# A change to a kernel

A Trainium2 kernel in raw Bass. Each change is traced through the code before it is run; then its result is given, and at the end why.

## The inputs

From the reference program:

~~~python
D_MODEL = 2048
BATCH = 1
SEQ = 256
DEPTH = 1
MEM_LEN = 256
RWKV_HEADS = 16
RWKV_HEAD_DIM = 64
RWKV_WIDTH = RWKV_HEADS * RWKV_HEAD_DIM
ATT_Q_HEADS = 16
ATT_KV_HEADS = 4
ATT_HEAD_DIM = 64
ATT_WIDTH = ATT_Q_HEADS * ATT_HEAD_DIM
ATT_KV_WIDTH = ATT_KV_HEADS * ATT_HEAD_DIM
MIX_WIDTH = RWKV_WIDTH + ATT_WIDTH
WINDOW = 128
BLOCK = 128
DECAY_RANK = 96
ICLR_RANK = 96
VRES_RANK = 64
GATE_RANK = 256
GN_EPS = 64e-5
RWKV_COLS = 3 * RWKV_WIDTH + 2 * DECAY_RANK + 2 * ICLR_RANK + GATE_RANK
IN_COLS = RWKV_COLS + ATT_WIDTH + 2 * ATT_KV_WIDTH
N_BUCKETS = 32
MAX_DISTANCE = 128
XATT_HEADS = 4
XATT_HEAD_DIM = 128
XATT_WIDTH = XATT_HEADS * XATT_HEAD_DIM
N_GROUPS = 4
EXPERTS_PER_GROUP = 8
TOP_K = 2
D_EXPERT = 512
EPS = 1e-6
NEG_INF = -1e30
kernel_name = "hymba_rwkv7_swa_hmoe_encoder"
~~~

The reference program's inputs, by name, type and shape:

~~~text
x: float32 [1, 256, 2048]
mem: float32 [1, 256, 2048]
w_in: float32 [1, 2048, 5248]
shift_prev: float32 [1, 3712]
shift_next: float32 [1, 3712]
decay_w0: float32 [1, 2, 1024]
decay_w2: float32 [1, 2, 96, 1024]
iclr_a0: float32 [1, 2, 1024]
iclr_a2: float32 [1, 2, 96, 1024]
gate_w2: float32 [1, 256, 1024]
vres_v0: float32 [0, 1024]
vres_w1: float32 [0, 1024, 64]
vres_w2: float32 [0, 64, 1024]
k_k: float32 [1, 1024]
k_a: float32 [1, 1024]
r_k: float32 [1, 1024]
ln_x_gain: float32 [1, 1024]
ln_x_bias: float32 [1, 1024]
att_sink: float32 [1, 16]
att_out_gain: float32 [1, 1024]
rel_bias_table: float32 [32, 16]
w_out: float32 [1, 2048, 2048]
norm_mix: float32 [1, 2048]
norm_xatt: float32 [1, 2048]
mem_norm: float32 [1, 2048]
xatt_wq: float32 [1, 2048, 512]
xatt_wk: float32 [1, 2048, 512]
xatt_wv: float32 [1, 2048, 512]
xatt_wo: float32 [1, 512, 2048]
norm_moe: float32 [1, 2048]
router_coarse_w: float32 [1, 2048, 4]
router_coarse_b: float32 [1, 4]
router_fine_w: float32 [1, 2048, 32]
router_fine_b: float32 [1, 4, 8]
expert_w_gate: float32 [1, 4, 8, 2048, 512]
expert_w_up: float32 [1, 4, 8, 2048, 512]
expert_w_down: float32 [1, 4, 8, 512, 2048]
final_norm: float32 [2048]
~~~

## The kernel

This version passes the check below. Parts that the changes do not touch are left out, as marked.

~~~python
import math
from contextlib import ExitStack
import numpy as np
import concourse.bass as bass
from concourse import mybir
F32 = mybir.dt.float32
I32 = mybir.dt.int32
ALU = mybir.AluOpType
ACT = mybir.ActivationFunctionType
AX = mybir.AxisListType
ds = bass.ds
P = 128
D, T, TB = 2048, 256, 2
KD = D // P
C = 1024
CT = C // P
DR = 96
# ... lines 18 to 22 left out
NE, NG, EPG, F = 32, 4, 8, 512
# ... lines 24 to 28 left out
SLOT = KD * F
ID, BO, MK, SM, SU, ON, IO, TV, LT, HB, TH, IC = 0, 128, 256, 512, 768, 896, 1024, 1088, 1092, 1156, 1157, 1161
NCST = 1225
P_MIX, P_XATT, P_MEM, P_MOE, P_SP, P_SN = 0, 16, 32, 48, 64, 94
# ... lines 33 to 53 left out
    large = 8 + (np.log(np.maximum(n, 8).astype(np.float32) / np.float32(8))
                 / np.float32(math.log(16.0)) * np.float32(8)).astype(np.int32)
    bucket = np.where(r > 0, 16, 0) + np.where(n < 8, n, np.minimum(large, 15))
    onehot = (bucket[None, :] == np.arange(32)[:, None]).astype(np.float32)
    band = np.where(n <= P, 0.0, -1e30).astype(np.float32)[None, :].repeat(AH, 0)
    return {"cst": c, "bucket": onehot, "band": np.ascontiguousarray(band)}
class Chain:
    def __init__(self, eng, sem):
        self.eng, self.sem, self.base, self.n = eng, sem, 0, 0
    def add(self, ins):
        ins.then_inc(self.sem, 1)
        self.n += 1
    def sync(self):
        self.eng.wait_ge(self.sem, self.base + self.n)
    def link(self, ins):
        self.add(ins)
        self.sync()
    def enter(self, i, per):
        self.before = self.base + self.n
        self.base, self.n = self.before + i * per, 0
    def leave_as(self, per):
        assert self.n == per, (self.n, per)
    def after_passes(self):
        self.base, self.n, self.sem = 0, 0, self.fresh
    def leave(self, per, times):
        assert self.n == per, (self.n, per)
        self.base, self.n = self.before + per * times, 0
def encoder(nc, a, out):
    with ExitStack() as ctx:
        def sb(name, shape, dt=F32):
            return ctx.enter_context(nc.sbuf_tensor(name, shape, dt))
        def sem(name):
            return ctx.enter_context(nc.semaphore(name))
        ring = sb("ring", [P, 3, SLOT])
        wide = sb("wide", [P, SLOT])
        hnT = wide[:, 0:SLOT // 2].rearrange("p (c t) -> p c t", t=T)
        tokA = sb("tokA", [P, TB, D])
        rest = sb("rest", [P, 40 * T])
        rkv = rest[:, 0:24 * T].rearrange("p (c t) -> p c t", t=T)
        aa = rest[:, 24 * T:40 * T].rearrange("p (z c t) -> p z c t", z=2, t=T)
        sw = wide[:, SLOT // 2:SLOT].rearrange("p (z c t) -> p z c t", z=2, t=T)
        gg = sb("gg", [P, CT, T])
        tmp = sb("tmp", [P, 2064])
        cst = sb("cst_sb", [P, NCST])
        prm = sb("prm", [P, 208])
        dprm = sb("dprm", [P, 40])
        st = sb("st", [P, 64])
        exps = sb("exps", [P, 32])
        warm = sb("warm", [P, 1])[:]
        ps = ctx.enter_context(nc.psum_tensor("ps", [P, 8, 512], F32))
        ident = cst[:, ID:ID + P]
        tokB = sw[:].rearrange("p z c t -> p z (c t)")
        ringf = ring[:].rearrange("p s n -> p (s n)")
        tokAf = tokA[:].rearrange("p b d -> p (b d)")
        rkvf = rest[:, 0:24 * T]
        def slot_k(s, n=F):
            return ring[:, s, 0:KD * n].rearrange("p (k n) -> p k n", n=n)
        def slot_d(s):
            return ring[:, s, :].rearrange("p (k n) -> p k n", n=D)
        lw = rkvf[:, 0:3 * C].rearrange("p (j c) -> p j c", j=3)
        gw2 = rkvf[:, 4096:6144].rearrange("p (k c) -> p k c", k=2)
        lact = tmp[:, 0:1536].rearrange("p (i t) -> p i t", t=T)
        raw = tmp[:, 1536:2052].rearrange("p (i t) -> p i t", t=T + 2)
        qT = tokAf[:, 0:2048].rearrange("p (i t) -> p i t", t=T)
        kx = tokAf[:, 2048:3072].rearrange("p (g e t) -> p g e t", g=2, e=2)
# ... lines 119 to 124 stand in the diff
        probT = late[:, 2560:3584].rearrange("p (i e b q) -> p i e b q", i=2, e=2, b=2)
        yaT = hnT[:, CT:KD, :]
        Vtok = hnT[:, 0:CT, :].rearrange("p c t -> p (c t)").rearrange("p (b n) -> p b n", b=2)
        relw = late[0:AH, 3584:4096]
        bucket = late[0:32, 4096:4608]
        band = late[0:AH, 4608:5120]
        relT = late[0:32, 5120:5136]
        negm = late[:, 5136:5168].rearrange("p (b h) -> p b h", b=2)
        den = late[:, 5168:5200].rearrange("p (b h) -> p b h", b=2)
        skt = late[:, 5200:5232].rearrange("p (b h) -> p b h", b=2)
        sinkb = late[:, 5232:5248]
        yajunk = late[:, 0:2048].rearrange("p (b c) -> p b c", b=2)
        ya = late[:, 5632:7680].rearrange("p (b c) -> p b c", b=2)
        sht_late = late[:, 7680:8192].rearrange("p (i t) -> p i t", t=T)
        early = ring[:, 1, :]
        GG = early[:, 0:2048].rearrange("p (g e i m t) -> p g e i m t", g=4, e=2, i=2, m=2)
        GB, GK = GG[:, :, :, 0], GG[:, :, :, 1]
        XB = early[:, 2048:3072].rearrange("p (g e n) -> p g e n", g=4, e=2)
        X = early[:, 3072:4096].rearrange("p (g m e n) -> p g m e n", g=4, m=2, e=2)
        PRN = [early[:, o:o + 1536].rearrange("p (g e k n) -> p g e k n", g=4, e=2, k=3) for o in (4096, 5632)]
        TT = early[:, 7168:7424].rearrange("p (g n) -> p g n", g=4)
        AR = late[:, 0:1024].rearrange("p (z m t) -> p z m t", z=2, m=2)
        BT = late[:, 1024:1536].rearrange("p (z t) -> p z t", z=2)
        KT = late[:, 1536:2048].rearrange("p (z t) -> p z t", z=2)
        BKh = late[:, 2048:3072].rearrange("p (m z t) -> p m z t", m=2, z=2)
        NB = late[:, 3072:4608].rearrange("p (g n) -> p g n", g=4)
        SS = late[:, 5120:5376].rearrange("p (z i n) -> p z i n", z=2, i=2)
        RH = late[:, 7680:8192].rearrange("p (g t) -> p g t", g=4)
        nrm_ = tmp[:, 0:5 * T].rearrange("p (i t) -> p i t", t=T)
        Yp, DEV, VAR, DSQ, BNS = (nrm_[:, i] for i in range(5))
        ew = tokAf[:, 0:4096].rearrange("p (i t) -> p i t", t=T)
        (KKR, SQ, CS0, CS1, Q0, Q1, QA, E_R0, E_B0, E_A0, E_R1, E_B1, E_A1, KD0, KD1, BON) = range(16)
        memtok = rest[:, 24 * T:40 * T].rearrange("p (z c) -> p z c", z=2)
        memT = rkv[:, 0:16, :]
        kxT = rkv[:, 16:20, :]
        vx = rkvf[:, 20 * T:24 * T].rearrange("p (b n) -> p b n", b=2)
        qxT = gg[:, 0:4, :]
        oT = gg[:, 4:8, :]
        xp = tmp[:, 0:2048].rearrange("p (h b m) -> p h b m", h=4, b=2)
        xpT = sw[:, 0].rearrange("p (h b) t -> p h b t", b=2)
        gain_fin = memtok[:, 1, :]
        wr = cst[:, BO:BO + KD * NR].rearrange("p (k n) -> p k n", k=KD)
        rb = cst[:, BO + 576:BO + 576 + NR]
        gain_moe = cst[:, BO + 612:BO + 612 + KD]
        rt = tmp[:, 640:1400]
        xg = wide[:, 0:2048]
        xT = wide[:, 2048:4096].rearrange("p (k c) -> p k c", c=2 * CAP)
        ysb = wide[:, 4096:5120]
        aside = wide[:, 5120:SLOT]
        gained = wide[:, 2048:4096].rearrange("p (b d) -> p b d", b=2)
        row_junk = tmp[:, 1536:1536 + F]
        rows_junk = aside[:, 0:4 * F].rearrange("p (i n) -> p i n", n=F)
        ggf = gg[:].rearrange("p c t -> p (c t)")
        sil, hg, hgT = ggf[:, 0:T], ggf[:, T:2 * T], ggf[:, 2 * T:3 * T]
        OH = ggf[:, 3 * T:3 * T + 4 * CAP].rearrange("p (b e c) -> p b e c", b=2, e=2)
        OHT = ggf[:, 4 * T:6 * T].rearrange("p (e t) -> p e t", e=2)
        tab = tmp[:, 1400:1400 + 3 * NE].rearrange("p (j v) -> p j v", v=3)
        sqp = st[:, 40:48]
        sidx = sb("sidx", [P, 1], I32)
        nblk = sb("nblk", [P, 1], I32)
        def last_duo(d):
            return isinstance(d, int) and d == NE // 2 - 1
        def fin_part(b, h, n):
            o = D // 2 * n + F * h
            return tokA[:, b, o:o + F]
        wrel = nc.dram_tensor("wrel", (AH, 512), F32)
        h_dram = nc.dram_tensor("h_dram", (T, D), F32)
        FIN = ((0, 0, 0), (0, 0, 1), (0, 1, 0), (0, 1, 1), (1, 0, 0), (1, 0, 1), (1, 1, 0), (1, 1, 1))
        COMB_BANK = ((0, 2), (3, 1), (0, 2), (3, 1))
        PREV_BANK = ((2, 3), (5, 7), (2, 3), (5, 7))
        LAST_BANK = ((6, 7), (0, 2), (3, 1), (4, 5))
        w_in = a["w_in"].rearrange("(k p) n -> p k n", p=P)
        w_out = a["w_out"].rearrange("(k p) n -> p k n", p=P)
        RC = 3 * C
        RA = RC + 640
        stream = [(w_in[:, :, RC:RC + 384], 384), (w_in[:, :, RC + 384:RC + 640], 256), (w_in[:, :, RA + C:RA + C + F], F)]
        stream += [(w_in[:, :, RA + F * n:RA + F * n + F], F) for n in range(2)]
        stream += [(w_in[:, :, F * n:F * n + F], F) for n in range(6)]
        stream += [(w_out[:, :, F * n:F * n + F], F) for n in range(4)]
        stream += [(a[n].rearrange("(k p) n -> p k n", p=P), F) for n in ("xatt_wk", "xatt_wv", "xatt_wq")]
        stream += [(a["xatt_wo"].rearrange("(k p) n -> p k n", p=P), D)]
        where = [0, 1, 2] + [(n + 1) % 2 for n in range(3, 11)] + [(n + 1) % 3 for n in range(11, 19)]
        uses = [where[:n + 1].count(where[n]) for n in range(19)]
        static = [where.count(s) for s in range(3)]
        pieces = [8 if n in (3, 4) else 1 for n in range(19)]
        arrived = [16 * sum(pieces[m] for m in range(n + 1) if where[m] == where[n]) for n in range(19)]
        begun = [max(arrived[n] for n in range(19) if where[n] == s) for s in range(3)]
        L_OUT, L_K, L_V, L_Q, L_O = 11, 15, 16, 17, 18
        landed = [sem(f"landed{s}") for s in range(3)]
        used = [sem(f"used{s}") for s in range(3)]
        names = """x_in0 x_in1 first_var first_std first_hn cst_in par_in par_in_pool lora_in rel_in wrel_out bias_in0 bias_in1 x2_in mem_in gain_in route_in
        gathered h_out landed_b up_rest dn_lo dn_hi out_done zeroed prm_tr prm_ok dve_chain dve_chain2 act_chain
        sq_done var_done std_done rw_nrm rw_vare rw_std hn_done hn_tr hn_ev_a hn_ev_v tile_mm tile_ev tile_sh lora_act
        lora_mm lora_ev v_tr v_ev rel_mm rel_ok sc_mm sc_sum sc_max pr_done pt_tr pt_ev o_mm ya_done ya_sq ya_hn
        ya_tr ya_ev rw_sq rw_n2 rw_bonus_in rw_bon rw_q rw_exp rw_prep rw_n2e rw_y0e rw_gram rw_mask rw_gnow rw_v0 rw_sums rw_pv rw_kv rw_x0
        rw_x0ev rw_pt rw_pte rw_rh rw_tte rw_r1 rw_xf rw_xe rw_y0 rw_s rw_se rw_ys rw_yp
        rw_mu rw_dsq rw_var rw_out op_mm op_add xk_mm xk_ev xs_mm xs_max xs_exp xs_p xs_tr xs_trev xo_mm xo_ev
        xw_mm xw_add r_wr r_rows r_tr r_ev r_evv r_mm r_m r_pos r_posok r_oh r_ohv r_tab r_tabok r_cnt r_cntv
        m_gate m_sil m_up m_hg m_tr m_xe m_htr m_hT m_dn m_ya m_yv r_oht r_ohtok r_vals r_pick fin_a comb added w_part gate_rest fin_o pool_step""".split()
        S = {n: sem(n) for n in names}
        PLACE = (ring[:, 2, :], ring[:, 0, :], rest[:, 0:SLOT], ring[:, 1, :])
        PLACE_SEM = (landed[2], landed[0], S["landed_b"], landed[1])
        PLACE_BASE = (begun[2], begun[0], 0, begun[1])
        KA = (SLOT - 5120) // F
        def in_k(m):
            return PLACE[m % 4].rearrange("p (k n) -> p k n", n=F)
        def in_d(m):
            return PLACE[m % 4].rearrange("p (k n) -> p k n", n=D)
        block = ctx.enter_context(nc.Block())
        def rows(eng, part, done="par_in"):
            def by(v, n):
# ... lines 236 to 250 stand in the diff
            for b in range(TB):
                sp.dma_start(tokA[:, b], xv[:, b]).then_inc(S[f"x_in{b}"], 16)
            rows(sp, 1)
            for n in range(19):
                s = where[n]
                src, w = stream[n]
                dst = slot_d(s) if w == D else slot_k(s, w)
                if uses[n] > 1:
                    sp.wait_ge(used[s], uses[n] - 1)
                if n == 2:
                    for q, name in ((0, "decay_w2"), (64, "iclr_a2")):
                        sp.dma_start(lw[q:q + 64], a[name].rearrange("z (i j) c -> (z i) j c", j=3)).then_inc(S["lora_in"], 16)
                    sp.dma_start(gw2, a["gate_w2"].rearrange("(k p) c -> p k c", p=P)).then_inc(S["lora_in"], 16)
                    sp.wait_ge(S["prm_tr"], 1)
                if n == 12:
                    sp.wait_ge(S["rw_yp"], CT)
                if n in (3, 4):
                    for j in range(4):
                        d = dst[:, :, P * j:P * j + P].rearrange("p k (e n) -> p k e n", e=2)
                        v = src.rearrange("p k (e j n) -> p k e j n", e=2, j=4)[:, :, :, j, :]
                        for e in range(2):
                            sp.dma_start(d[:, :, e], v[:, :, e]).then_inc(landed[s], 16)
                else:
                    sp.dma_start(dst, src).then_inc(landed[s], 16)
            def gate_up(m, name, e):
                sp.dma_start(PLACE[m % 4], a[name][ds(e, 1)].rearrange("o (p k) n -> p (o k n)", p=P)).then_inc(PLACE_SEM[m % 4], 16)
            def down(m, e):
                dst = PLACE[m % 4].rearrange("p (h x) -> p h x", h=2)
                src = a["wd"][ds(e, 1)].rearrange("o (h p c) n -> p (o h) (c n)", h=2, p=P)
                sp.dma_start(dst, src).then_inc(PLACE_SEM[m % 4], 16)
            def columns(name, e):
                return a[name][e].rearrange("(p k) n -> p (k n)", p=P)
            def put_aside():
                sp.dma_start(aside, columns("wu", 1)[:, F * (KD - KA):SLOT]).then_inc(S["up_rest"], 16)
            def quad(q, j0, begins=False, ends=False):
                for r in range(4):
                    j, m = j0 + r, 3 * r
                    sp.wait_ge(S["m_dn"], 2 * j - 1)
                    gate_up(m, "wg", 4 * q + r)
                    sp.wait_ge(S["m_gate"], j + 1)
                    if begins and r == 1:
                        n = F * (KD - KA)
                        sp.dma_start(PLACE[0][:, 0:n], columns("wu", 1)[:, 0:n]).then_inc(PLACE_SEM[0], 16)
                        put_aside()
                    elif ends and r == 3:
                        for h, done in ((0, PLACE_SEM[2]), (1, S["up_rest"])):
                            c = slice(SLOT // 2 * h, SLOT // 2 * h + SLOT // 2)
                            sp.dma_start(PLACE[2][:, c], columns("wu", NE - 1)[:, c]).then_inc(done, 16)
                    else:
                        gate_up(m + 1, "wu", 4 * q + r)
                    sp.wait_ge(S["m_up"], j + 1)
                    if ends and r == 3:
                        last = a["wd"][NE - 1].rearrange("(h p c) n -> p h c n", h=2, p=P)
                        for n, h, done in ((0, 0, PLACE_SEM[3]), (0, 1, S["dn_lo"]), (1, 0, S["dn_hi"]), (1, 1, S["dn_hi"])):
                            c = slice(D // 2 * n, D // 2 * n + D // 2)
                            sp.dma_start(in_d(3)[:, 2 * h:2 * h + 2, c], last[:, h, :, c]).then_inc(done, 16)
                    else:
                        down(m + 2, 4 * q + r)
            sp.wait_ge(used[2], static[2])
            gate_up(0, "wg", 0)
            sp.wait_ge(used[0], static[0])
            gate_up(1, "wu", 0)
            sp.wait_ge(S["xo_mm"], XH)
            down(2, 0)
            for q in range(4):
                dst = PLACE[3].rearrange("p (k q n) -> p k q n", q=4, n=F)[:, :, q]
                src = a["wg"][1].rearrange("(p k q) n -> p k q n", p=P, q=4)[:, :, q]
                sp.wait_ge(S["xw_mm"], 2 * q + 2)
                sp.dma_start(dst, src).then_inc(S["gate_rest"] if q < 3 else PLACE_SEM[3], 16)
# ... lines 320 to 328 left out
            for part, k0, k1 in ((1, 0, 4), (2, 4, 8), (3, 8, KD - KA)):
# ... lines 330 to 364 left out
            for b in range(TB):
                for n, done in ((0, "fin_a"), (1, "fin_o")):
                    q = slice(D // 2 * n, D // 2 * n + D // 2)
                    sp.wait_ge(S[done], 2 * b + 2)
# ... lines 369 to 371 left out
        def _(pool):
            pool.memset(warm, 1.0)
            pool.memset(praw[:, :, :], 0.0).then_inc(S["zeroed"], 1)
# ... lines 375 to 381 left out
            for dst, src in ((bucket, a["bucket"]), (relT, a["rel_bias_table"]), (band, a["band"])):
                pool.dma_start(dst, src).then_inc(S["rel_in"], 16)
# ... lines 384 to 409 left out
            for n in range(8):
                q, b = n // 2, n % 2
                pool.wait_ge(S["xw_add"], n + 1)
                pool.tensor_copy(tokB[:, b, :].rearrange("p (k q) -> p k q", k=KD)[:, :, 32 * q:32 * q + 32],
                                 tokA[:, b, F * q:F * q + F].rearrange("p (q k) -> p k q", k=KD)).then_inc(S["r_rows"], 1)
# ... lines 415 to 438 left out
        NORMS = [(tokA, tokB, tokB, hnT, P_MIX), (memtok, tokB, memtok, memT, P_MEM),
# ... lines 440 to 443 left out
        def _(act):
# ... lines 445 to 457 left out
            def turned(n):
                dst, g = NORMS[n][3], NORMS[n][4]
                for k in range(2, KD, 4):
                    act.wait_ge(S["hn_tr"], KD // 2 * n + k // 2 + 1)
                    for c in (k, k + 1):
                        src = ps[:, k // 2, T * (c % 2):T * (c % 2) + T]
                        ins = A(dst[:, c, :], src, ACT.Copy, scale=prm[:, g + c:g + c + 1])
                    ins.then_inc(S["hn_ev_a"], 1)
# ... lines 466 to 470 left out
            act.wait_ge(S["prm_ok"], 1)
# ... lines 472 to 477 left out
            def lora_out(c):
                act.wait_ge(S["lora_mm"], c + 1)
                for z in range(2):
                    A(sw[:, z, c, :], ps[:, 2 + z, 0:T], ACT.Sigmoid, bias=prm[:, P_W0 + 8 * z + c:P_W0 + 8 * z + c + 1])
                    A(aa[:, z, c, :], ps[:, 4 + z, 0:T], ACT.Sigmoid, bias=prm[:, P_A0 + 8 * z + c:P_A0 + 8 * z + c + 1])
# ... lines 483 to 555 left out
            for c in range(CT):
                act.wait_ge(S["ya_tr"], c // 2 * 2 + 2)
                A(yaT[:, c, :], ps[:, 2 + c // 2, T * (c % 2):T * (c % 2) + T], ACT.Copy,
                  scale=prm[:, P_AG + c:P_AG + c + 1]).then_inc(S["ya_ev"], 1)
# ... lines 560 to 713 left out
                        act.wait_ge(S["comb"], 4 * j + 4)
                        act.wait_ge(S["m_dn"], 2 * j + 3)
                        A(ysb[:, F:2 * F], ps[:, 5, :], ACT.Copy).then_inc(S["m_yv"], 1)
                    if i == 0:
                        turned_rows(j, b * (NE // 2) + d)
                job(0, 0, first=True)
                job(0, 1)
                with act.Fori(1, NE // 2 - 1) as d:
                    job(d, 0)
                    job(d, 1)
                job(NE // 2 - 1, 0)
                job(NE // 2 - 1, 1, last=True)
            for i, (n, t, h) in enumerate(FIN):
                if i < 4:
                    continue
                act.wait_ge(S["added"], blocks * (8 * NE) + (i + 1))
                square(i, n, t, h).then_inc(S["sq_done"], 1)
                if i == 6:
                    act.wait_ge(S["var_done"], 6)
                    A(stat(5, 2)[:, 0:1], stat(5, 1)[:, 0:1], ACT.Sqrt).then_inc(S["std_done"], 1)
            act.wait_ge(S["var_done"], 7)
            A(stat(5, 2)[:, 1:2], stat(5, 1)[:, 1:2], ACT.Sqrt).then_inc(S["std_done"], 1)
            act.wait_ge(S["var_done"], 9)
            for t in range(TB):
                for h in range(2):
                    A(fin_part(t, h, 0), gained[:, t, F * h:F * h + F], ACT.Copy, scale=stat(5, 2)[:, t:t + 1]).then_inc(S["fin_a"], 1)
        @block.vector
        def _(dve):
            dc = Chain(dve, S["dve_chain"])
            dc.fresh = S["dve_chain2"]
            V = nc.vector
            def rstd(n, width, eps, turn_):
                V.tensor_scalar(stat(n, 1), stat(n, 0), 1.0 / width, eps, ALU.mult, ALU.add).then_inc(S["var_done"], 1)
                dve.wait_ge(S["std_done"], turn_)
                dc.link(V.reciprocal(stat(n, 2), stat(n, 2)))
            def normed(n):
                src, _, dst, _, _ = NORMS[n]
                dve.wait_ge(S["sq_done"], 2 * n + 2)
                rstd(n, D, EPS, n + 1)
                for b in range(TB):
                    ins = V.tensor_scalar(dst[:, b, :], src[:, b, :], stat(n, 2)[:, b:b + 1], None, ALU.mult)
                    if b == 0:
                        dc.add(ins)
                    else:
                        ins.then_inc(S["hn_done"], 1)
            vals = rt[:, 516:708].rearrange("p (b e v) -> p b e v", b=2, e=NE)
            def block_rstd(n, b, turn_):
                one = slice(b, b + 1)
                V.tensor_scalar(stat(n, 1)[:, one], stat(n, 0)[:, one], 1.0 / D, EPS, ALU.mult, ALU.add).then_inc(S["var_done"], 1)
                dve.wait_ge(S["std_done"], turn_)
                dc.link(V.reciprocal(stat(n, 2)[:, one], stat(n, 2)[:, one]))
            def turned(n):
                dst, g = NORMS[n][3], NORMS[n][4]
                for k in range(0, KD, 4):
                    dve.wait_ge(S["hn_tr"], KD // 2 * n + k // 2 + 1)
                    for c in (k, k + 1):
                        src = ps[:, k // 2, T * (c % 2):T * (c % 2) + T]
                        ins = V.tensor_scalar(dst[:, c, :], src, prm[:, g + c:g + c + 1], None, ALU.mult)
                    ins.then_inc(S["hn_ev_v"], 1)
            for b in range(TB):
                one = slice(b, b + 1)
                dve.wait_ge(S["sq_done"], b + 1)
                V.tensor_scalar(stat(0, 1)[:, one], stat(0, 0)[:, one], 1.0 / D, EPS, ALU.mult, ALU.add).then_inc(S["first_var"], 1)
                dve.wait_ge(S["first_std"], b + 1)
                dc.link(V.reciprocal(stat(0, 2)[:, one], stat(0, 2)[:, one]))
                V.tensor_scalar(tokB[:, b, :], tokA[:, b, :], stat(0, 2)[:, one], None, ALU.mult).then_inc(S[("first_hn", "hn_done")[b]], 1)
# ... lines 780 to 786 stand in the diff
            dc.link(V.tensor_scalar(dprm[:, 30:38], prm[:, P_KA:P_KA + 8], -1.0, 1.0, ALU.mult, ALU.add))
            def shift(m, n, dst, col, rows_, scratch):
                dve.wait_ge(S["tile_ev"], m + 1)
                r, o = raw[0:rows_, n % 2], scratch[0:rows_, n % 2]
                dc.link(V.tensor_scalar(o, r[:, 1:T + 1], dprm[0:rows_, col:col + 1], None, ALU.mult))
                dc.link(V.scalar_tensor_tensor(o, r[:, 0:T], prm[0:rows_, P_SP + col:P_SP + col + 1], o, ALU.mult, ALU.add))
                V.scalar_tensor_tensor(dst, r[:, 2:T + 2], prm[0:rows_, P_SN + col:P_SN + col + 1], o, ALU.mult, ALU.add).then_inc(S["tile_sh"], 1)
            dve.wait_ge(S["hn_done"], 1)
            for m in range(5):
                shift(m, m, lact[:, m, :], 24 + m, P, sht)
            dve.wait_ge(S["rel_mm"], 1)
            V.tensor_tensor(relw, ps[0:AH, 2, :], band, ALU.add).then_inc(S["rel_ok"], 1)
            def o_out(i):
                jq, qb = i // 2, i % 2
                h = 8 * (jq // 4) + jq % 4
                dve.wait_ge(S["o_mm"], i + 1)
                dst = ya[:, qb, :].rearrange("p (h n) -> p h n", n=64)[:, h:h + 5:4, :]
                V.tensor_copy(dst, ps[:, 2 + i % 2, 0:P].rearrange("p (e n) -> p e n", e=2)).then_inc(S["ya_done"], 1)
            def biased(i):
                jq, qb = i // 2, i % 2
                h = 8 * (jq // 4) + jq % 4
                hs = slice(h, h + 5, 4)
                if qb == 0:
                    dve.wait_ge(S[f"bias_in{jq % 2}"], 16 * (jq // 2 + 1))
                dve.wait_ge(S["sc_mm"], i + 1)
                if i >= 2:
                    dve.wait_ge(S["pt_tr"], i - 1)
                pr = prob[:, i % 2]
                last = BAND - 1 - (P if qb == 0 else 0)
                keys = slice(last, last - T if last >= T else None, -1)
                V.scalar_tensor_tensor(pr, ps[:, 4 + i % 2, :].rearrange("p (e j) -> p e j", e=2), 0.125,
                                       bias[:, jq % 2, :, keys], ALU.mult, ALU.add).then_inc(S["sc_sum"], 1)
                dve.wait_ge(S["sc_sum"], i + 1)
                dc.link(V.tensor_reduce(negm[:, qb, hs], pr, AX.X, ALU.max))
                dc.link(V.tensor_tensor(negm[:, qb, hs], negm[:, qb, hs], sinkb[:, hs], ALU.max))
                V.tensor_scalar(negm[:, qb, hs], negm[:, qb, hs], -1.0, None, ALU.mult).then_inc(S["sc_max"], 1)
            def projected(j):
                shift(17 + j, 5 + j, rkv[:, j, :], j, P, sht if j < 17 else sht_late)
            dve.wait_ge(S["lora_ev"], CT)
            dve.wait_ge(S["rel_in"], 64)
            for j in range(18):
                projected(j)
                if j >= 2:
                    o_out(j - 2)
                if j < 16:
                    biased(j)
            dve.wait_ge(S["sc_max"], 16)
            V.tensor_tensor(skt, negm, sinkb.unsqueeze(1).broadcast_to([P, 2, AH]), ALU.add).then_inc(S["sc_sum"], 1)
            projected(18)
            dve.wait_ge(S["ya_sq"], 1)
            dc.link(V.tensor_tensor(den, den, skt, ALU.add))
            dc.link(V.reciprocal(den, den))
            dve.wait_ge(S["ya_done"], 16)
            for b in range(TB):
                y4 = ya[:, b, :].rearrange("p (h n) -> p h n", n=64)
                V.tensor_tensor(y4, y4, den[:, b, :].unsqueeze(2).broadcast_to([P, AH, 64]), ALU.mult).then_inc(S["ya_done"], 1)
            gam, gam_now = exps[:, 0:8], exps[:, 8:16]
            th = exps[:, 20:28]
            def of(base, p):
                return prm[:, ds(p + base, 1)]
            def tile_of(arr, p):
                return arr[:, ds(p, 1), :].rearrange("p o t -> p (o t)")
            def halves(f):
                for e in range(2):
                    f(e, slice(CH * e, CH * e + CH))
# ... lines 852 to 1091 left out
            gains = prm[:, P_MOE:P_MOE + KD].unsqueeze(2).broadcast_to([P, KD, NR])
# ... lines 1093 to 1202 left out
            def x_out(duo):
                gains = gain_moe[:, :].unsqueeze(2).broadcast_to([P, KD, 2 * CAP])
# ... lines 1205 to 1228 left out
                    V.scalar_tensor_tensor(hg, ps[:, 1, 0:T], tab[:, ds(2 * d + i, 1), 1], sil, ALU.mult, ALU.mult).then_inc(S["m_hg"], 1)
                    dve.wait_ge(S["m_htr"], j + 2)
                    V.tensor_copy(hgT, ps[:, 6, 0:T]).then_inc(S["m_hT"], 1)
                    if not first and not last:
                        add_rows(j - 1, 0, COMB_BANK)
                        add_rows(j - 1, 1, COMB_BANK)
                    if i == 0 and not last_duo(d):
                        dve.wait_ge(S["r_oht"], duo + 1)
                        one_hot(0, d + 1)
                        one_hot(1, d + 1).then_inc(S["r_ohv"], 1)
                    if not first and not last:
                        add_rows(j - 1, 2, COMB_BANK)
                        add_rows(j - 1, 3, COMB_BANK)
                    if last:
                        dc.link(V.tensor_scalar(pos, pos, -float(CAP), None, ALU.add))
                        one_hot(0, 0)
                        one_hot(1, 0).then_inc(S["r_ohv"], 1)
                        add_rows(j, 0, LAST_BANK)
                        add_rows(j, 1, LAST_BANK)
                        dve.wait_ge(S["gain_in"], 16)
                        dve.wait_ge(S["added"], 8 * j + 12)
                        for t in range(TB):
                            for h in range(2):
                                V.tensor_tensor(gained[:, t, F * h:F * h + F], fin_part(t, h, 0), gain_fin[:, F * h:F * h + F], ALU.mult)
                    if last:
                        picked(duo + 1)
                        add_rows(j, 2, LAST_BANK)
                        add_rows(j, 3, LAST_BANK)
                    else:
                        dve.wait_ge(S["comb"], 4 * j + 4)
                        dve.wait_ge(S["m_dn"], 2 * j + 3)
                        V.tensor_copy(ysb[:, F:2 * F], ps[:, 5, :]).then_inc(S["m_yv"], 1)
                    if i and not last:
                        x_out(duo + 1)
                x_out(b * (NE // 2))
                job(0, 0, first=True)
                job(0, 1)
                with dve.Fori(1, NE // 2 - 1) as d:
                    job(d, 0)
                    job(d, 1)
                job(NE // 2 - 1, 0)
                job(NE // 2 - 1, 1, last=True)
                dc.leave_as(1)
            dc.after_passes()
            def last_var(t, squares):
                dve.wait_ge(S["sq_done"], squares)
                dc.link(V.tensor_reduce(stat(5, 0)[:, t:t + 1], sqp[:, 4 * t:4 * t + 4], AX.X, ALU.add))
                V.tensor_scalar(stat(5, 1)[:, t:t + 1], stat(5, 0)[:, t:t + 1], 1.0 / D, EPS, ALU.mult, ALU.add).then_inc(S["var_done"], 1)
            def last_rstd(t):
                dve.wait_ge(S["std_done"], 6 + t)
                V.reciprocal(stat(5, 2)[:, t:t + 1], stat(5, 2)[:, t:t + 1]).then_inc(S["var_done"], 1)
                dve.wait_ge(S["var_done"], 8 + t)
            last_var(0, 14 + 2)
            last_var(1, 14 + 4)
            last_rstd(0)
            last_rstd(1)
            for t in range(TB):
                for h in range(2):
                    V.scalar_tensor_tensor(fin_part(t, h, 1), fin_part(t, h, 1), stat(5, 2)[:, t:t + 1],
                                           gain_fin[:, D // 2 + F * h:D // 2 + F * h + F], ALU.mult, ALU.mult).then_inc(S["fin_o"], 1)
        @block.tensor
        def _(pe):
            mm = nc.tensor.matmul
            tr = nc.tensor.transpose
            pe.wait_ge(S["cst_in"], 16)
            pe.wait_ge(S["par_in"], 16 * 12)
# ... lines 1295 to 1300 stand in the diff
                for k in range(KD):
                    for b in range(TB):
                        o = T * (k % 2) + P * b
                        ins = tr(ps[:, k // 2, o:o + P], src[:, b, P * k:P * k + P], ident)
                    if k % 2:
# ... lines 1306 to 1327 stand in the diff
                view = slot_k(s, w)
                return lambda *x: n if x[0] == 0 else view[:, x[1], o:o + (n - 1) * step + 1:step]
            def leave(s, m):
                pe.wait_ge(S["tile_mm"], m)
                pe.sem_inc(used[s], 1)
            def lora_up(c):
                if c == 0:
                    pe.wait_ge(S["lora_in"], 48)
                    pe.wait_ge(S["lora_act"], 2)
                    pe.wait_ge(S["rel_ok"], 1)
                if c >= 1:
                    pe.wait_ge(S["lora_ev"], c)
                q = slice(P * c, P * c + P)
                for j in range(3):
                    for g in range(4):
                        r = slice(32 * g, 32 * g + 32)
                        mm(ps[:, 2 + g, 0:T], lw[r, j, q], lact[r, j, :], start=j == 0, stop=j == 2)
                for k in range(2):
                    ins = mm(ps[:, 6, 0:T], gw2[:, k, q], lact[:, 3 + k, :], start=k == 0, stop=k == 1)
                ins.then_inc(S["lora_mm"], 1)
            landing(0)
            for m in range(3):
                tile(m, cols(0, 384, m, P, 3))
            leave(0, 3)
            landing(1)
            for m in range(3, 5):
                tile(m, cols(1, 256, P * (m - 3), P))
            leave(1, 5)
            landing(2)
            for m in range(5, 7):
                tile(m, cols(2, F, P * (m - 5), P))
            for b in range(TB):
                pe.wait_ge(S["tile_ev"], 6 + b)
                for k in range(KD):
                    ins = mm(ps[:, 1 - b, 0:T], hnT[:, k, P * b:P * b + P], slot_k(2)[:, k, T:2 * T], start=k == 0, stop=k == KD - 1)
                ins.then_inc(S["tile_mm"], 1)
            leave(2, 9)
            for i in range(CT):
                n = 3 + i // 4
                if i % 4 == 0:
                    landing(n)
                tile(9 + i, cols(where[n], F, P * (i % 4), P))
                if i % 4 == 3:
                    leave(where[n], 10 + i)
                if i == 0:
                    pe.wait_ge(S["rel_in"], 64)
                    mm(ps[0:AH, 2, :], relT, bucket, start=True, stop=True).then_inc(S["rel_mm"], 1)
                else:
                    lora_up(i - 1)
            lora_up(CT - 1)
            def scores(i):
                jq, qb = i // 2, i % 2
                if i >= 2:
                    pe.wait_ge(S["sc_sum"], i - 1)
                mm(ps[:, 4 + i % 2, :], qT[:, jq, P * qb:P * qb + P], kx[:, jq // 4].rearrange("p e t -> p (e t)"), start=True, stop=True).then_inc(S["sc_mm"], 1)
            def turn_p(i):
                pe.wait_ge(S["pr_done"], i + 1)
                if i >= 2:
                    pe.wait_ge(S["pt_ev"], i - 1)
                for e in range(2):
                    for b in range(TB):
                        o = P * (2 * e + b)
                        ins = tr(ps[:, 6 + i % 2, o:o + P], prob[:, i % 2, e, P * b:P * b + P], ident)
                ins.then_inc(S["pt_tr"], 1)
            def values(i):
# ... lines 1393 to 1425 left out
            for c in range(CT):
                for b in range(TB):
                    o = T * (c % 2) + P * b
                    ins = tr(ps[:, 2 + c // 2, o:o + P], ya[:, b, P * c:P * c + P], ident)
                ins.then_inc(S["ya_tr"], 1)
            def v_turn(n):
# ... lines 1432 to 1437 left out
                for c in range(4):
                    ins = tr(ps[:, 6 + b, P * c:P * c + P], rkv[:, 16 + 4 * (n // 2) + c, P * b:P * b + P], ident)
# ... lines 1440 to 1444 left out
            def pair_(p, first, last):
# ... lines 1446 to 1475 left out
                def turned_keys(g):
                    z, b = g // 2, g % 2
                    pe.wait_ge(S["rw_v0"], 4 * p + g + 1)
                    for e, r, q, o in tiles():
                        f, t = half_of(e), P * b + CH * r
                        ins = mm(ps[o, 2 * g + e, CH:P], AR[f, z, 0, t:t + CH], ident[f, f], start=True, stop=True)
                    ins.then_inc(S["rw_x0"], 1)
                for g in range(4):
                    z, b = g // 2, g % 2
                    pe.wait_ge(S["rw_mask"], 4 * p + g + 1)
                    for e, r, q, _ in tiles():
                        mm(ps[q, 2 * g, P + CH * e:P + CH * e + CH], GB[q, g, e, 0, :], ident[q, q], start=True, stop=True)
                    for e, r, q, o in tiles():
                        mm(ps[o, 2 * g + e, 0:CH], GK[q, g, e, 0, :], value(q, b, e), start=True, stop=True)
                    for m in range(2):
                        ins = tr(ps[:, 2 * g, T + P * m:T + P * m + P], BKh[:, m, z, P * b:P * b + P], ident)
# ... lines 1492 to 1495 left out
                for n in range(24):
# ... lines 1497 to 1521 left out
                    for e, r, q, o in tiles():
                        ins = mm(ps[o, 2 * g + e, CH:P], ident[q, q], src[q, g, e, 1, :], start=False, stop=True)
# ... lines 1524 to 1608 left out
            order = [k for k in range(KD) if k != CT - 1] + [CT - 1]
# ... lines 1610 to 1628 left out
            pe.wait_ge(S["hn_ev_a"], 8)
            pe.wait_ge(S["hn_ev_v"], 8)
            def features(n, x, count):
                landing(n)
                s = where[n]
                for f in range(4):
                    for k in range(KD):
                        ins = mm(ps[:, f, 0:T], slot_k(s)[:, k, P * f:P * f + P], x[:, k, :], start=k == 0, stop=k == KD - 1)
# ... lines 1637 to 1641 left out
            for b in range(TB):
                for k in range(KD):
                    ins = mm(ps[:, 4 + b, :], memT[:, k, P * b:P * b + P], slot_k(where[L_V])[:, k, :], start=k == 0, stop=k == KD - 1)
# ... lines 1645 to 1650 left out
            pe.wait_ge(S["hn_ev_a"], 12)
            pe.wait_ge(S["hn_ev_v"], 12)
# ... lines 1653 to 1659 left out
            def head_turn(h):
# ... lines 1661 to 1663 left out
                for m in range(TB):
                    for b in range(TB):
                        o = T * m + P * b
                        ins = tr(ps[:, 4 + h % 2, o:o + P], xp[:, h, b, P * m:P * m + P], ident)
# ... lines 1668 to 1676 left out
            for f in range(XH + 1):
                if f < XH:
                    if f >= 2:
                        pe.wait_ge(S["xk_ev"], 5 + f)
                    for k in range(KD):
                        ins = mm(ps[:, f % 2, 0:T], slot_k(where[L_Q])[:, k, P * f:P * f + P], hnT[:, k, :], start=k == 0, stop=k == KD - 1)
# ... lines 1683 to 1700 left out
            def row_turn(n):
# ... lines 1702 to 1707 left out
                for i in range(4):
                    o = F * (n // 2) + P * i
                    bank = TR_BANK[n] + (n == 7 and i >= 2)
                    ins = tr(ps[:, bank, P * i:P * i + P], tokA[:, b, o:o + P], ident)
                ins.then_inc(S["r_tr"], 1)
            def row_logits(n):
# ... lines 1714 to 1719 left out
                for k in range(4 * (n // 2), 4 * (n // 2) + 4):
                    ins = mm(ps[:, 6 + b, 0:NR], hnT[:, k, P * b:P * b + P], wr[:, k, :], start=k == 0, stop=k == KD - 1)
# ... lines 1722 to 1765 left out
            def turn(duo, i):
# ... lines 1767 to 1769 left out
                for k in range(4 * i, 4 * i + 4):
                    ins = tr(ps[:, 2 + i % 2, P * (k % 4):P * (k % 4) + P], xg[:, P * k:P * k + P], ident)
# ... lines 1772 to 1774 left out
            def gate_part(m, i, q):
                for k in range(4 * q, 4 * q + 4):
                    for h in range(2):
                        ins = mm(ps[CAP * h:CAP * h + CAP, 0, 0:T], xT[:, k, CAP * i:CAP * i + CAP], in_k(m)[:, k, T * h:T * h + T],
                                 start=k == 0, stop=k == KD - 1)
                return ins
            def up_part(m, i, q, second):
                for k in range(4 * q, 4 * q + 4):
                    if second and k >= KD - KA:
                        w = aside.rearrange("p (k n) -> p k n", n=F)[:, k - (KD - KA), :]
                    else:
                        w = in_k(m)[:, k, :]
                    for h in range(2):
                        ins = mm(ps[CAP * h:CAP * h + CAP, 1, 0:T], xT[:, k, CAP * i:CAP * i + CAP], w[:, T * h:T * h + T],
                                 start=k == 0, stop=k == KD - 1)
# ... lines 1790 to 1812 left out
            with pe.Fori(0, blocks) as b:
                def job(quad, r, first=False, last=False):
# ... lines 1815 to 1862 left out
                    if i == 0:
                        pe.wait_ge(S["r_cnt"], duo + 1)
                        for t in range(TB):
                            ins = tr(ps[:, 7, P * t:P * t + P], OH[:, t].rearrange("p e c -> p (e c)"), ident)
# ... lines 1867 to 1875 left out
                    for c in range(2):
                        ins = tr(ps[:, 6, P * c:P * c + P], hg[:, c:T:2], ident)
# ... lines 1878 to 1926 left out
def kernel(**inputs):
# ... lines 1928 to 1942 left out
    aps = {n: nc.dram_tensor(f"in_{n}", v.shape, F32, kind="ExternalInput").ap() for n, v in arrays.items()}
# ... lines 1944 to 1947 left out
~~~

## The check

Each version is built for the chip and then run in the instruction-level simulator with its race detector on. The run must end, and the outputs must be finite and agree with the reference within bounds. A version can fail by a data race, a semaphore race, a deadlock, NaN or inf, wrong values, a read of memory that it has not written, or a refusal by the build. The simulator fills memory that was never written with NaN and refuses most reads of bytes that still belong to an earlier tile. The race detector takes semaphore waits and drains, with what follows from them, as order. Queue order serves between TensorE's matmuls and transposes, except in the row-tile case below; on another engine it does not order a compute instruction's write after an earlier compute instruction's read, whatever the distance. It also counts as data races, when nothing orders them, two engines on one PSUM bank and 32-partition quadrant, reads included; two matmuls from different row tiles of one tiling mode into one bank and quadrant; and two Pool instructions in which different Q7 cores both read or both write the same 16 partitions, the cores being counted from each operand's start partition. A wait on an engine's compute instruction covers its earlier compute instructions. Most reads of SBUF or PSUM bytes last written under another tensor's name are refused, padding included.

## Change 1, to the kernel above

~~~diff
--- before.py
+++ after.py
@@ -119,6 +119,7 @@
         vtok = tokAf[:, 3072:3584].rearrange("p (b n) -> p b n", b=2)
         sht = tokAf[:, 3584:4096].rearrange("p (i t) -> p i t", t=T)
         praw = ring[:, 2, 0:256].rearrange("p (i n) -> p i n", i=2)
+        plow = ring[0:2, 2, 256:256 + 4 * DR]
         late = ring[:, 2, :]
         bias = late[:, 0:4 * BAND].rearrange("p (i e j) -> p i e j", i=2, e=2)
         prob = late[:, 1536:2560].rearrange("p (i e j) -> p i e j", i=2, e=2)
@@ -236,15 +237,15 @@
                 return v.rearrange("(r n) -> r n", n=n)
             todo = [(0, r, by(a[name], P)) for r, name in ((P_MIX, "norm_mix"), (P_XATT, "norm_xatt"), (P_MEM, "mem_norm"), (P_MOE, "norm_moe"))]
             for r, name in ((P_SP, "shift_prev"), (P_SN, "shift_next")):
-                todo += [(0, r, by(a[name][0:RC], P)), (0, r + 24, a[name][RC:RC + 4 * DR].rearrange("(n r) -> r n", r=3)),
+                todo += [(0, r, by(a[name][0:RC], P)), (2, (r - P_SP) // (P_SN - P_SP), by(a[name][RC:RC + 4 * DR], 4 * DR)),
                          (0, r + 27, by(a[name][RC + 4 * DR:RC + 640], P))]
             todo += [(1, r - P, a[name].rearrange("z (r n) -> (z r) n", n=P)) for r, name in ((P_W0, "decay_w0"), (P_A0, "iclr_a0"))]
             todo += [(1, r - P, by(a[name], P)) for r, name in ((P_KK, "k_k"), (P_KA, "k_a"), (P_RK, "r_k"), (P_LG, "ln_x_gain"),
                                                                (P_LB, "ln_x_bias"), (P_AG, "att_out_gain"))]
             eng.wait_ge(S["zeroed"], 1)
             for i, r, src in todo[part::3]:
-                every_third = r in (P_SP + 24, P_SN + 24)
-                eng.dma_start(praw[r:r + src.shape[0], i, 0:src.shape[1]], src, allow_slow_non_contiguous=every_third).then_inc(S[done], 16)
+                dst = plow[r:r + 1] if i == 2 else praw[r:r + src.shape[0], i, 0:src.shape[1]]
+                eng.dma_start(dst, src).then_inc(S[done], 16)
         @block.sync
         def _(sp):
             xv = a["x"].rearrange("(b p) d -> p b d", p=P)
@@ -780,7 +781,12 @@
                 if b == 0:
                     dve.wait_ge(S["prm_tr"], 1)
                     V.tensor_copy(prm[:, 0:208], ps[:, 7, 0:208]).then_inc(S["prm_ok"], 1)
-            dve.wait_ge(S["prm_ok"], 1)
+                    dve.wait_ge(S["prm_ok"], 1)
+                    low = ps[:, 7, 208:214].rearrange("p (j i) -> p i j", i=2)
+                    dc.add(V.tensor_copy(prm[:, P_SP + 24:P_SP + 27], low[:, 0, :]))
+                    V.tensor_copy(prm[:, P_SN + 24:P_SN + 27], low[:, 1, :]).then_inc(S["prm_ok"], 1)
+            dve.wait_ge(S["prm_ok"], 2)
+            dc.sync()
             turned(0)
             dc.link(V.tensor_tensor(dprm[:, 0:30], prm[:, P_SP:P_SP + 30], prm[:, P_SN:P_SN + 30], ALU.add))
             dc.link(V.tensor_scalar(dprm[:, 0:30], dprm[:, 0:30], -1.0, 1.0, ALU.mult, ALU.add))
@@ -1295,6 +1301,8 @@
             pe.wait_ge(S["par_in_pool"], 16 * 6)
             for i in range(2):
                 ins = tr(ps[:, 7, P * i:P * i + P], praw[:, i, :], ident)
+            for j in range(3):
+                ins = tr(ps[:, 7, 208 + 2 * j:210 + 2 * j], plow[:, j:j + 4 * DR - 2:3], ident[0:2, 0:2])
             ins.then_inc(S["prm_tr"], 1)
             def turn(n):
                 src = NORMS[n][2]
@@ -1306,22 +1314,23 @@
                         ins.then_inc(S["hn_tr"], 1)
             def landing(n):
                 pe.wait_ge(landed[where[n]], arrived[n])
-            pe.wait_ge(S["prm_ok"], 1)
             for b in range(TB):
                 pe.wait_ge(S[("first_hn", "hn_done")[b]], 1)
                 for k in range(KD):
+                    if b == 0 and k == KD - 2:
+                        pe.wait_ge(S["prm_ok"], 2)
                     o = T * (k % 2) + P * b
                     ins = tr(ps[:, k // 2, o:o + P], tokB[:, b, P * k:P * k + P], ident)
                     if b and k % 2:
                         ins.then_inc(S["hn_tr"], 1)
-            pe.wait_ge(S["hn_ev_a"], 4)
-            pe.wait_ge(S["hn_ev_v"], 4)
             def tile(m, w):
                 rows_ = w(0)
                 if m >= 2:
                     pe.wait_ge(S["tile_ev"], m - 1)
                 for k in range(KD):
                     lhs = w(1, k)
+                    if m == 0 and k % 2 == 0:
+                        pe.wait_ge(S[("hn_ev_v", "hn_ev_a")[k // 2 % 2]], k // 4 + 1)
                     ins = mm(ps[0:rows_, m % 2, 0:T], lhs, hnT[:, k, :], start=k == 0, stop=k == KD - 1)
                 ins.then_inc(S["tile_mm"], 1)
             def cols(s, w, o, n, step=1):
~~~

### Trace

1. Hunks in order.
   - H1: new view `plow`, ring slot 2, partitions 0-1, columns 256..639.
   - H2: the two every-third loads become `(2, 0 or 1, [1,384])`, going to `plow[r:r+1]`; the non-contiguous flag goes.
   - H3 (DVE): two [P,3] copies from PSUM bank 7, columns 208..213, into `prm`; `prm_ok` reaches 2; `dc.add` and `dc.sync` are new.
   - H4 (PE): three [2,128] transposes into bank 7; `prm_tr` moves to the last of them.
   - H5 (PE): the `prm_ok` wait moves to b=0, k=14 with value 2; the `hn_ev_a`/`hn_ev_v` waits of 4 become per-pair waits inside `tile(0)`.

2. Sources of H2. `P_SP`=64 and `P_SN`=94, so `(r - P_SP) // (P_SN - P_SP)` is 0 and 1. `by(v, 384)` on 384 elements gives [1,384], equal to `plow[r:r+1]`. The list still has 4+6+2+6 = 18 entries, six per third, so `16 * 12` and `16 * 6` still count every load. The two new loads have indices 5 and 8, both in third 2. Each destination is one contiguous row of 1536 bytes.

3. Do the loads collide with other users of slot 2? `praw` is columns 0..255 and its memset stops there; `plow` starts at 256. `bucket`, `relT` and `band` start at column 4096 or later. Stream load n=2 covers the whole slot, but after `sp.wait_ge(S["prm_tr"], 1)`, and `prm_tr` now rides on the last plow transpose; the Trainium skill's TensorE page says MATMULs complete in program order, so that increment also covers the praw reads. Both plow rows are wholly written before PE's `par_in`/`par_in_pool` waits release, whichever queue takes them. No unwritten byte is read.

4. praw rows 88..90 and 118..120 no longer receive a DMA. `pool.memset(praw[:, :, :], 0.0)` covers them, so the full transposes carry zeros there, not NaN, and `prm` gets zeros that must be replaced later.

5. Transposes. `plow[:, j:j + 382:3]` has ceil(382/3) = 128 elements; for j=2 the last index is 383, inside 384. The result is [128,2], into `ps[:, 7, 208+2j:210+2j]`, with `ident[0:2, 0:2]` as the two-row identity. K=2 starting at partition 0 is legal, and the elements are fp32 into PSUM. Column 208+2j+i, partition n, holds vector i at element 3n+j. The old layout had row r, column n equal to element 3n+r. This also matches `cols(0, 384, m, P, 3)`, which takes weight columns m, m+3, and so on.

6. Is anything needed overwritten? The praw transposes fill columns 0..255 of bank 7; columns 208..255 come from praw i=1 rows 80 and up, and `prm` takes only `0:208`. A first flag clears written bits over the bank but not data, so columns 0..207 survive. Could columns 208..213 add instead of overwrite? If `tr` carries the first flag it overwrites. Without it, the previous content is the zeros of rows 80..85, so even an add would give the right value. Values hold either way.

7. Row tiles: the praw transposes use all 128 rows; the three plow ones use the row strip at 0. The conflict rule names different row tiles of one tiling mode. The three plow ones share one tile, and the full-array ones are another mode that includes that strip. Completion is in program order. No PSUM conflict follows from the stated rule.

8. DVE side. `low` is `"p (j i) -> p i j"` with i=2: `low[:, 0, :]` reads 208, 210, 212 (shift_prev), `low[:, 1, :]` reads 209, 211, 213 (shift_next). Targets are `prm` 88..90 and 118..120. Does the big copy land after the small ones? `dve.wait_ge(S["prm_ok"], 1)` stands between them, so the write order is fixed. One PSUM input each and fp32 output into SBUF: legal.

9. Are the small copies visible to `dprm`? Chain count: the b=0 reciprocal makes 1, `dc.add` makes 2, the b=1 reciprocal makes 3 and its link waits for 3. `dc.sync()` waits for 3 again, and `prm_ok` 2 covers the second copy. The increments all come from DVE in order, and `Chain` recomputes base plus n, so later targets shift by one consistently; `leave_as` tests a count reset by `enter`. Closed.

10. `act.wait_ge(S["prm_ok"], 1)`: can the second increment meet it early? DVE issues the small copies only after seeing 1, so value 1 always means the big copy. ACT's printed reads of `prm` use columns at `P_MIX` 0..15 and the decay, iclr and att-gain columns from `praw` i=1, at 128 and above. None overlap 88..90 or 118..120, so the later DVE writes do not race with them.

11. The moved PE wait. For b=0, k=0..13 write banks 0..6 without `prm_ok`. Old value 1 ordered PE only behind the DVE b=0 work and its bank 7 read; `first_hn` 1 still orders the scaled b=0 rows. Bank 7 is first overwritten at k=14, and `pe.wait_ge(S["prm_ok"], 2)` precedes it. That value is on the last small copy and covers the earlier two reads. At b=1 the same engine has already passed the wait.
    - Cycle? DVE needs `prm_tr`, which PE incremented before this loop; PE then waits for DVE instructions that need nothing later from PE. No cycle.
    - PE reads `tokB[:, 0]` while DVE writes `tokB[:, 1]`: different halves of `sw`, and b=1 is behind `hn_done` 1.

12. The split evacuation waits. DVE `turned(0)` visits k=0,4,8,12, banks 0,2,4,6; ACT visits k=2,6,10,14, banks 1,3,5,7. In `tile(0)`:
    - k=0 waits `hn_ev_v` 1: chunks 0,1.
    - k=2 waits `hn_ev_a` 1: chunks 2,3.
    - k=8 has k//2=4, even: `hn_ev_v` 3: chunks 8,9.
    - k=14 waits `hn_ev_a` 4: chunks 14,15.
    Odd k shares its pair's wait, and the increment is on the second chunk, covering the first. Every `hnT` chunk is written before it is read.

13. Bank conflict from starting early? `tile(0)` writes bank 0, whose only evacuation is DVE k=0, finished at `hn_ev_v` 1. DVE and ACT meanwhile read banks 1..7. `tile(1)` writes bank 1 after all waits of `tile(0)`, including `hn_ev_a` 4. So every bank is free before any later tile or LoRA matmul. The old pair of 4s is fully replaced: k=12 asks `hn_ev_v` 4 and k=14 asks `hn_ev_a` 4.

14. Deadlock through the new waits? DVE's `turned(0)` needs `prm_ok` 2, its own earlier work, and `hn_tr` values PE emits in the b=1 loop, before `tile(0)`. ACT needs `hn_tr` 2,4,6,8 likewise. The omitted ACT lines between are unchanged. No cycle closes.

15. Weighing. Riskiest new access: the reuse of bank 7 at b=0, k=14 against the DVE small copies, closed by `pe.wait_ge(S["prm_ok"], 2)`. Next is the early bank 0 matmul, closed by `hn_ev_v` 1. A small doubt remains over the builder's acceptance of the 2-row transposes, though shapes and placement fit the rules. The forecast is a pass.

Verdict before the run: it passes the check (chance of passing: 88 in 100).

### Result

The version passed the check. It also gave the right result on a Trainium2 chip.

## Why change 1 passed

A near version failed with a data race:

~~~text
RaceCondition: Single-core race (core 0)
WRITE(prm) without proper synchronization with prior op WRITE(prm) which is DVE instruction #4, but this WRITE is only synchronized with DVE instructions through #2.
Prior Instruction I-1891 : DVE TensorCopy wait:S[prm_tr]>=1 out=[dt.float32@prm_set:[[208, 128], [1, 208]]] in=[dt.float32@ps_set+3584:[[4096, 128], [1, 208]]]  update:S[prm_ok]++1
Current Instruction I-1892 : DVE TensorCopy out=[dt.float32@prm_set+88:[[208, 128], [1, 3]]] in=[dt.float32@ps_set+3792:[[4096, 128], [2, 3]]] 
~~~

From that version to this one:

~~~diff
--- before.py
+++ after.py
@@ -782,8 +782,10 @@
                     dve.wait_ge(S["prm_tr"], 1)
                     V.tensor_copy(prm[:, 0:208], ps[:, 7, 0:208]).then_inc(S["prm_ok"], 1)
-                    for i, r in ((0, P_SP), (1, P_SN)):
-                        low = ps[:, 7, 208:214].rearrange("p (j i) -> p i j", i=2)
-                        V.tensor_copy(prm[:, r + 24:r + 27], low[:, i, :])
-            dve.wait_ge(S["prm_ok"], 1)
+                    dve.wait_ge(S["prm_ok"], 1)
+                    low = ps[:, 7, 208:214].rearrange("p (j i) -> p i j", i=2)
+                    dc.add(V.tensor_copy(prm[:, P_SP + 24:P_SP + 27], low[:, 0, :]))
+                    V.tensor_copy(prm[:, P_SN + 24:P_SN + 27], low[:, 1, :]).then_inc(S["prm_ok"], 1)
+            dve.wait_ge(S["prm_ok"], 2)
+            dc.sync()
             turned(0)
             dc.link(V.tensor_tensor(dprm[:, 0:30], prm[:, P_SP:P_SP + 30], prm[:, P_SN:P_SN + 30], ALU.add))
@@ -1317,5 +1319,5 @@
                 for k in range(KD):
                     if b == 0 and k == KD - 2:
-                        pe.wait_ge(S["prm_ok"], 1)
+                        pe.wait_ge(S["prm_ok"], 2)
                     o = T * (k % 2) + P * b
                     ins = tr(ps[:, k // 2, o:o + P], tokB[:, b, P * k:P * k + P], ident)
~~~

The easiest place to break was `prm` columns 88..90 and 118..120, which DVE now writes twice. `V.tensor_copy(prm[:, 0:208], ps[:, 7, 0:208])` puts zeros there, because those `praw` rows hold only the memset. The two three-column copies then replace the zeros.

DVE issue order does not order these writes. The check's statement takes semaphore waits and drains as order, and lets queue order serve between TensorE's matmuls and transposes, except in the row-tile case. The Trainium skill's VectorE page likewise says the DRAIN between DVE ops is not a data-visibility fence.

The near version had `dve.wait_ge(S["prm_ok"], 1)` only after the loop, behind the small copies, and no wait between them and the big copy. Its message names the pair: I-1892 writes three columns at `prm_set+88`, I-1891 wrote all 208. I-1891 is DVE instruction #4, and the later write was ordered only through #2, the reciprocal that `dc.link` waits on. The passing version waits on the increment that I-1891 carries, so the big copy has landed first.

The second `prm_ok` increment serves PE. At k=14 transposes reach bank 7, and `pe.wait_ge(S["prm_ok"], 2)` keeps them behind both small reads. The near version waited there for 1, which leaves those reads uncovered: likely a second fault, not run.

For `dprm`, the b=1 reciprocal's `dc.link` already waits past both small copies, so `dc.sync()` repeats an order already held.

The trace in hindsight. Step 8 decided it: it asked whether the big copy lands before the small ones and closed on `dve.wait_ge(S["prm_ok"], 1)`, the line whose absence at that place raced. Step 11 closed the bank 7 reuse.

Step 10 is false in part: "ACT's printed reads of `prm` use columns at `P_MIX` 0..15" and the later ones. ACT's `turned` takes its column from `NORMS[n][4]`, and a printed entry has `P_MEM`, so 32..47 are read too. They do not meet 88..90 or 118..120, so the conclusion stands.

Step 14 rests on omitted ACT lines. The result settles the doubt over the builder's acceptance of the 2-row transposes.

To carry over. When a small DVE write patches columns that an earlier DVE write also covers, check for a semaphore wait on the earlier write. When the patch also reads a PSUM bank, check that the next engine to write that bank waits for the last of those reads.
